# Four network blocks: gated mixing, convolutional FFN, attention and gated linear attention

A Trainium2 kernel in Tile, and a series of changes to it. Each change is traced through the code, then its result is given.

The kernel runs `block1_mix`, `ffn`, `attn2` and `gla` in turn on one core, with activations held as 128-partition tiles of the `g` tag (28 slots). Each gemm streams weight quads through `wquad`: a DMA fills a `raw` tile, ScalarE and VectorE split it into the parts `wh` and `wl`, and TensorE sums three products per chunk into PSUM tiles of tag `mm`; other PSUM work uses tag `ms`. `out_norm` projects, sums squares and returns the scaled result with its broadcast norm factor `pb`, and `resid` adds it to the residual and splits the sum into the next block's operands. `ahead` loads the first quads of the next block's gemm before `resid` begins. Tile derives every semaphore from the tile accesses and gives out slots tag by tag.

## The inputs

The reference program's inputs, by name, type and shape:

~~~text
x: float32 [1, 256, 2048]
rel_bias_table: float32 [32, 20]
w_in: float32 [1, 2048, 9984]
b_gate: float32 [1, 6144]
lam_q1: float32 [1, 64]
lam_k1: float32 [1, 64]
lam_q2: float32 [1, 64]
lam_k2: float32 [1, 64]
diff_subln_g: float32 [1, 128]
sinks: float32 [1, 8]
w_oa: float32 [1, 512, 2048]
w_ob: float32 [1, 512, 2048]
w_oc: float32 [1, 512, 2048]
w_out: float32 [1, 2048, 2048]
pre_mix_g: float32 [1, 2048]
post_mix_g: float32 [1, 2048]
pre_ffn_g: float32 [1, 2048]
post_ffn_g: float32 [1, 2048]
w_up: float32 [1, 2048, 11264]
conv_w: float32 [1, 3, 11264]
conv_b: float32 [1, 11264]
w_down: float32 [1, 5632, 2048]
meta_tokens_2: float32 [16, 2048]
pre_norm_2: float32 [2, 2048]
post_norm_2: float32 [2, 2048]
attn_w_in_2: float32 [1, 2048, 6144]
attn_q_norm_2: float32 [1, 128]
attn_k_norm_2: float32 [1, 128]
attn_w_out_2: float32 [1, 2048, 2048]
gla_w_in_2: float32 [1, 2048, 6176]
gla_gk_up_2: float32 [1, 2, 16, 1024]
gla_gk_bias_2: float32 [1, 2, 1024]
gla_o_norm_2: float32 [1, 512]
gla_w_out_2: float32 [1, 2048, 2048]
~~~

## The kernel

This version passes the check below. Parts that the changes do not touch are left out, as marked.

~~~python
import math
from contextlib import ExitStack
import numpy as np
import concourse.bass as bass
import concourse.tile as tile
from concourse import mybir
F32 = mybir.dt.float32
F32R = mybir.dt.float32r
AF = mybir.ActivationFunctionType
ALU = mybir.AluOpType
AX = mybir.AxisListType
PSUM = bass.MemoryType.PSUM
DRAM = bass.MemoryType.DRAM
P = 128
D = 2048
S = 256
NM = 16
T2 = S + NM
DFF = 5632
EPS = 1e-6
NEG = -1e30
NT1 = [(0, 128), (128, 128)]
NT2 = [(0, 128), (128, 128), (256, 16)]
_COLS = [
    ("pre_mix_g", 16), ("post_mix_g", 16), ("pre_ffn_g", 16), ("post_ffn_g", 16),
    ("pre_norm0", 16), ("post_norm0", 16), ("pre_norm1", 16), ("post_norm1", 16),
    ("b_gate", 48), ("conv_w0", 88), ("conv_w1", 88), ("conv_w2", 88), ("conv_b", 88),
    ("subln", 1), ("q_norm", 1), ("q_norm_s", 1), ("k_norm", 1), ("k_norm_s", 1), ("o_norm", 4),
]
COL = {}
# ... lines 31 to 34 left out
NCOL = _n
class Net:
    def __init__(self, tc, ctx, d, out):
        self.tc, self.nc, self.d, self.out = tc, tc.nc, d, out
        self.const = ctx.enter_context(tc.tile_pool(name="const", bufs=1))
        self.wp = ctx.enter_context(tc.tile_pool(name="wp", bufs=1))
        self.gp = ctx.enter_context(tc.tile_pool(name="gp", bufs=1))
        self.sm = ctx.enter_context(tc.tile_pool(name="sm", bufs=1))
        self.dr = ctx.enter_context(tc.tile_pool(name="dr", bufs=1, space=DRAM))
        self.alt = 0
        self.pre = {}
    def grp(self, T, name, dt=F32, n=4):
        return self.gp.tile([P, n, T], dt, tag="g", bufs=NG, name=name)
    def mm(self, name):
        return self.ps.tile([P, 512], F32, tag="mm", bufs=MMB, name=name)
    def ms(self, name):
        return self.ps.tile([P, 512], F32, tag="ms", bufs=8 - MMB, name=name)
    def small(self, shape, name, bufs=2, dt=F32):
        return self.sm.tile(shape, dt, tag=name, bufs=bufs, name=name)
    def temp(self, shape, name, bufs=2, dt=F32):
        return self.tmp.tile(shape, dt, tag=name, bufs=bufs, name=name)
    def col(self, name, i=0):
        c = COL[name] + i
        return self.cols[:, c:c + 1]
    def colb(self, name, i, n, T):
        c = COL[name] + i
        return self.cols[:, c:c + n, None].to_broadcast([P, n, T])
    def copy(self, out, in_):
        self.alt ^= 1
        if self.alt:
            self.nc.scalar.activation(out, in_, AF.Copy)
        else:
            self.nc.vector.tensor_copy(out, in_)
    def wquad(self, w, g, q, ncols=512, kc=4):
        if (w.name, g, q) in self.pre:
            return self.pre.pop((w.name, g, q))
        with self.tc.high_priority(offset=PRI):
            return self.wquad_(w, g, q, ncols, kc)
    def wquad_(self, w, g, q, ncols, kc):
        nc = self.nc
        raw = self.wp.tile([P, 4, 512], F32, tag="raw", bufs=RAWB, name="raw")
        nc.sync.dma_start(raw[:, :kc, :ncols], w[g, q].rearrange("p (k c) -> p k c", c=ncols))
        parts = []
        for j in range(0, kc, 2):
            wh = self.wp.tile([P, 2, 512], F32R, tag="wh", bufs=HLB, name="wh")
            wl = self.wp.tile([P, 2, 512], F32R, tag="wl", bufs=HLB, name="wl")
            r = raw[:, j:j + 2, :ncols]
            nc.scalar.activation(wh[:, :, :ncols], r, AF.Copy)
            nc.vector.tensor_sub(wl[:, :, :ncols], r, wh[:, :, :ncols].bitcast(F32))
            for i in range(2):
                parts.append((wh[:, i, :ncols], wl[:, i, :ncols]))
        return parts
    def ahead(self, w, g, n):
        for q in range(n):
            self.pre[w.name, g, q] = self.wquad_(w, g, q, 512, 4)
    def gemm(self, w, g, KQ, ah, al, T, ncols=512, t0=0, name="mm", kc=4):
        nc = self.nc
        nch = (ncols + P - 1) // P
        per = 2 if T == S else 1
        tiles = [self.mm(f"{name}{i}") for i in range((nch + per - 1) // per)]
        for q in range(KQ):
            for j, (wh, wl) in enumerate(self.wquad(w, g, q, ncols, kc)):
                h, l = ah[q][:, j, t0:t0 + T], al[q][:, j, t0:t0 + T]
                first, last = (q == 0 and j == 0), (q == KQ - 1 and j == kc - 1)
                for c in range(nch):
                    m = min(P, ncols - c * P)
                    o = tiles[c // per][:m, (c % per) * T:(c % per) * T + T]
                    end = last and (c % per == per - 1 or c == nch - 1)
                    cs = slice(c * P, c * P + m)
                    nc.tensor.matmul(o, wh[:, cs], h, start=first and c % per == 0, stop=False, skip_group_check=True)
                    nc.tensor.matmul(o, wh[:, cs], l, start=False, stop=False, skip_group_check=True)
                    nc.tensor.matmul(o, wl[:, cs], h, start=False, stop=end, skip_group_check=True)
        out = []
        for i, t in enumerate(tiles):
            n = min(per, nch - i * per)
            out.append((t[:, :n * T].rearrange("p (c t) -> p c t", t=T), i * per, n))
        return out
    def gemm_tok(self, w, g, KQ, ah, al, name="mt"):
        nc = self.nc
        tiles = [self.mm(f"{name}{i}") for i in range(2)]
        for q in range(KQ):
            for j, (wh, wl) in enumerate(self.wquad(w, g, q)):
                first, last = (q == 0 and j == 0), (q == KQ - 1 and j == 3)
                for t in range(2):
                    h, l = ah[q][:, j, t * P:t * P + P], al[q][:, j, t * P:t * P + P]
                    nc.tensor.matmul(tiles[t], h, wh, start=first, stop=False)
                    nc.tensor.matmul(tiles[t], l, wh, start=False, stop=False)
                    nc.tensor.matmul(tiles[t], h, wl, start=False, stop=last)
        return tiles
    def rcols(self, sq, toks, inv_d, name="rc"):
        return self.rcols_n([sq], toks, inv_d, name)
    def colsum(self, pc, sq, toks, first, last, i=0):
        n = len(toks)
        for j, (t0, m) in enumerate(toks):
            self.nc.tensor.matmul(pc[:m, i * n + j:i * n + j + 1], sq[:, t0:t0 + m], self.ones[:, 0:1],
                                  start=first and i == 0 and j == 0, stop=last, skip_group_check=True)
    def rcols_n(self, sqs, toks, inv_d, name):
        pc = self.ms("pc")
        for i, sq in enumerate(sqs):
            self.colsum(pc, sq, toks, True, True, i)
        return self.rpow(pc, len(sqs), toks, inv_d, name)
    def rpow(self, pc, k, toks, inv_d, name):
        nc = self.nc
        n = len(toks)
        c = self.small([P, 16], name + "c")
        full = n if toks[-1][1] == P else n - 1
        if full < n:
            nc.vector.memset(c[:, :n * k], 1.0)
        pv = pc[:, :n * k].rearrange("p (i j) -> p i j", j=n)
        cv = c[:, :n * k].rearrange("p (i j) -> p i j", j=n)
        nc.vector.tensor_scalar(cv[:, :, :full], pv[:, :, :full], inv_d, EPS, op0=ALU.mult, op1=ALU.add)
        if full < n:
            m = toks[-1][1]
            nc.vector.tensor_scalar(cv[:m, :, full:], pv[:m, :, full:], inv_d, EPS, op0=ALU.mult, op1=ALU.add)
        r = self.small([P, 16], name)
        nc.gpsimd.tensor_tensor(r[:, :n * k], c[:, :n * k], self.mhalf[:, :n * k], op=ALU.pow)
        return r
    def bcast(self, r, i0, toks, out):
        for j, (t0, m) in enumerate(toks):
            self.nc.tensor.matmul(out[:, t0:t0 + m], r[:m, i0 + j:i0 + j + 1].to_broadcast([m, P]), self.ident[:m, :m],
                                  start=True, stop=True)
    def rrow(self, sq, T, inv_d, name):
        toks = NT1 if T == S else NT2
        r = self.rcols(sq, toks, inv_d)
        pb = self.ms("pb")
        self.bcast(r, 0, toks, pb)
        R = self.small([P, T2], name, bufs=1)
        self.nc.vector.tensor_copy(R[:, :T], pb[:, :T])
        return R[:, :T], r
    def split(self, x, gname, gi, hi, lo, T, n=4):
        nc = self.nc
        for i in range(n):
            g = self.col(gname, gi + i)
            nc.scalar.activation(hi[:, i, :], x[:, i, :], AF.Copy, scale=g)
            nc.vector.scalar_tensor_tensor(lo[:, i, :], x[:, i, :], g, hi[:, i, :].bitcast(F32), op0=ALU.mult, op1=ALU.subtract)
    def sumsq(self, acc, x, T, first, n=4):
        nc = self.nc
        sq = self.grp(T, "sq")
        nc.scalar.activation(sq[:, :n, :T], x, AF.Square)
        for i in range(n):
            if first and i == 1:
                nc.gpsimd.tensor_add(acc, sq[:, 0, :T], sq[:, 1, :T])
            elif not first or i:
                nc.gpsimd.tensor_add(acc, acc, sq[:, i, :T])
    def out_norm(self, w, KQ, yh, yl, T, gname, name, nxt):
        nc = self.nc
        toks = NT1 if T == S else NT2
        acc = self.small([P, T2], "acc", bufs=2)[:, :T]
        zs = []
        for g in range(4):
            z = self.grp(T, f"{name}z{g}")
            zs.append(z)
            if g == 3:
                stat = self.ms("stat")
                self.colsum(stat, acc, toks, True, False)
            tiles = self.gemm(w, g, KQ, yh, yl, T, name=name)
            for b, (pv, c0, n) in enumerate(tiles):
                sq = self.small([P, 2, T2], "sqz", bufs=2)
                for i in range(n):
                    nc.scalar.activation(sq[:, i, :T], pv[:, i, :], AF.Square)
                    if g == 3:
                        self.colsum(stat, sq[:, i, :T], toks, False, c0 + i == 3)
                    elif g == 0 and c0 + i == 0:
                        nc.vector.tensor_copy(acc, sq[:, 0, :T])
                    else:
                        nc.vector.tensor_add(acc, acc, sq[:, i, :T])
                for i in range(n):
                    nc.vector.tensor_scalar(z[:, c0 + i, :], pv[:, i, :], self.col(gname, g * 4 + c0 + i), None, op0=ALU.mult)
        if nxt is not None:
            self.ahead(*nxt)
        r = self.rpow(stat, 1, toks, 1.0 / D, "rc")
        pb = self.ms("pb")
        self.bcast(r, 0, toks, pb)
        return zs, pb
    def resid(self, zs, pb, xs, T, gname, name):
        nc = self.nc
        hs, ls = [], []
        T1 = xs[0].shape[2]
        acc = self.small([P, T2], "acc", bufs=2)[:, :T1]
        R = self.small([P, T2], "Rz", bufs=1)[:, :T]
        nc.scalar.activation(R, pb[:, :T], AF.Copy)
        for g in range(4):
            z, x = zs[g], xs[g]
            hi, lo = self.grp(T1, f"{name}h{g}", F32R), self.grp(T1, f"{name}l{g}", F32R)
            step = 1 if g == 0 else 4
            for i in range(0, 4, step):
                zz = z[:, i:i + step, :T]
                nc.vector.tensor_mul(zz, zz, (R if g else pb[:, :T])[:, None, :].to_broadcast([P, step, T]))
                nc.vector.tensor_add(x[:, i:i + step, :T], x[:, i:i + step, :T], zz)
                for k in range(i, i + step):
                    gc = self.col(gname, g * 4 + k)
                    nc.scalar.activation(hi[:, k, :], x[:, k, :], AF.Copy, scale=gc)
                    nc.vector.scalar_tensor_tensor(lo[:, k, :], x[:, k, :], gc, hi[:, k, :].bitcast(F32), op0=ALU.mult, op1=ALU.subtract)
            hs.append(hi)
            ls.append(lo)
        for g in range(4):
            self.sumsq(acc, xs[g], T1, g == 0)
        Rn, rc = self.rrow(acc, T1, 1.0 / D, "Rn")
        return hs, ls, Rn, rc
    def evac(self, out, pv, R, n, T, scale=None):
        Rb = R[:, None, :T].to_broadcast([P, n, T])
        if scale is None:
            self.nc.vector.tensor_mul(out, pv, Rb)
        else:
            self.nc.vector.scalar_tensor_tensor(out, pv, scale, Rb, op0=ALU.mult, op1=ALU.mult)
    def consts(self):
        nc, d = self.nc, self.d
        self.cols = self.const.tile([P, NCOL], F32, name="cols")
        nc.gpsimd.dma_start(self.cols, d["cols"])
        self.ident = self.const.tile([P, P], F32, name="ident")
        nc.gpsimd.dma_start(self.ident, d["ident"])
        self.ones = self.const.tile([P, 1], F32, name="ones")
        nc.vector.memset(self.ones, 1.0)
        self.mhalf = self.const.tile([P, 16], F32, name="mhalf")
        nc.vector.memset(self.mhalf, -0.5)
    def bias_rows(self):
        nc, d = self.nc, self.d
        W = 384
        tab = self.gp.tile([32, 20], F32, tag="g", bufs=NG, name="tab")
        oh = self.gp.tile([32, W], F32, tag="g", bufs=NG, name="oh")
        mk = self.gp.tile([20, W], F32, tag="g", bufs=NG, name="mk")
# ... lines 256 to 261 left out
        rows = self.dr.tile([20, W], F32, name="rows")
        nc.gpsimd.dma_start(rows, mk)
        skew = self.dr.tile([20, P * (W + 1)], F32, name="skew")
# ... lines 265 to 267 left out
    def bias_tile(self, h0):
        W = 384
        t = self.grp(S, f"bias{h0}")
        sk = self.skew[h0:h0 + 4, :P * W].rearrange("h (p w) -> p h w", w=W)[:, :, P - 1:P - 1 + S]
        self.nc.gpsimd.dma_start(t, sk)
        return t
    def softmax4(self, maps, sinks=None):
        nc = self.nc
        E = self.temp([P, 4, 384], "E", bufs=2)
# ... lines 277 to 304 left out
    def scaled(self, E, ri, i):
        for t, sl in ((0, slice(0, 256)), (1, slice(256, 384))):
            c = 2 * i + t
            self.nc.vector.tensor_scalar(E[:, i, sl], E[:, i, sl], ri[:, c:c + 1], None, op0=ALU.mult)
    def pv(self, pr, v, out):
        nc = self.nc
        pt = self.ms("pt")
        nc.tensor.transpose(pt[:, 0:128], pr[:, 256:384], self.ident)
        nc.tensor.transpose(pt[:, 128:256], pr[:, 0:128], self.ident)
        nc.tensor.transpose(pt[:, 256:384], pr[:, 128:256], self.ident)
        pts = self.temp([P, 384], "pts", bufs=2)
        self.copy(pts, pt[:, :384])
        nc.tensor.matmul(out[:, 0:256], v[:, 0, :], pts[:, 0:256], start=True, stop=False)
        nc.tensor.matmul(out[:, 128:256], v[:, 1, :], pts[:, 256:384], start=False, stop=True)
    def to_parts(self, x, name, T=S):
        hi, lo = self.grp(T, name + "h", F32R), self.grp(T, name + "l", F32R)
        return hi, lo
    def put_parts(self, x, hi, lo):
        self.nc.scalar.activation(hi, x, AF.Copy)
        self.nc.vector.tensor_sub(lo, x, hi.bitcast(F32))
    def block1_mix(self):
# ... lines 326 to 357 left out
        nc.gpsimd.dma_start(snk, d["sinks"].partition_broadcast(P))
        def proj(gi, name, scale=None, ncols=512):
            t = self.grp(S, name)
            for pv, c0, n in self.gemm(w_in, gi, 4, ah, al, S, name=name) if ncols == 512 else \
                    self.gemm(d["w_in_b"], 0, 4, ah, al, S, ncols=ncols, name=name):
                self.evac(t[:, c0:c0 + n, :], pv, R, n, S, scale)
            return t
        def proj_tok(gi, name):
            v = self.gp.tile([P, 2, 512], F32, tag="g", bufs=NG, name=name)
            for t, pt in enumerate(self.gemm_tok(w_in, gi, 4, ah, al, name)):
                nc.vector.tensor_scalar(v[:, t, :], pt, rc[:, t:t + 1], None, op0=ALU.mult)
            return v
# ... lines 370 to 417 left out
        vb = self.gp.tile([P, 2, P], F32, tag="g", bufs=NG, name="vb")
# ... lines 419 to 432 left out
        for b, (w_o, yh, yl) in enumerate(((d["w_oa"], yah, yal), (d["w_ob"], ybh, ybl), (d["w_oc"], ych, ycl))):
            for g in range(4):
                th = self.temp([P, 4, S], "th")
                for pv, c0, n in self.gemm(w_in, 7 + 4 * b + g, 4, ah, al, S, name="gate"):
                    self.evac(th[:, c0:c0 + n, :], pv, R, n, S)
                    for i in range(n):
                        c = c0 + i
                        nc.scalar.activation(th[:, c, :], th[:, c, :], AF.Tanh, bias=hb[:, 16 * b + 4 * g + c:16 * b + 4 * g + c + 1],
                                             scale=0.5)
                if b == 0:
                    mix[g] = self.grp(S, f"mix{g}")
                for pv, c0, n in self.gemm(w_o, g, 1, [yh], [yl], S, name="wo"):
                    thv, mv = th[:, c0:c0 + n, :], mix[g][:, c0:c0 + n, :]
                    dst = mv if b == 0 else thv
                    nc.vector.scalar_tensor_tensor(dst, thv, 1.0, pv, op0=ALU.add, op1=ALU.mult)
                    if b:
                        nc.vector.tensor_add(mv, mv, thv)
        mh, ml = [], []
        for g in range(4):
            hi, lo = self.grp(S, f"mh{g}", F32R), self.grp(S, f"ml{g}", F32R)
            nc.scalar.activation(hi, mix[g], AF.Copy, scale=0.5)
            nc.vector.scalar_tensor_tensor(lo, mix[g], 0.5, hi.bitcast(F32), op0=ALU.mult, op1=ALU.subtract)
            mh.append(hi)
            ml.append(lo)
        dump(self, "mix", mh, ml)
        xs = self.unstash(d["x"], "xr")
        zs, pb = self.out_norm(d["w_out"], 4, mh, ml, S, "post_mix_g", "wout", (d["w_up"], 0, 2))
        return zs, pb, xs
    def stash(self, xs, name):
        t = self.dr.tile([P, 16, xs[0].shape[2]], F32, name=name)
        for g in range(4):
            self.nc.gpsimd.dma_start(t[:, 4 * g:4 * g + 4, :], xs[g])
        return t
    def unstash(self, t, name, meta=None):
        xs = []
        T = t.shape[2]
        for g in range(4):
            x = self.grp(T if meta is None else T2, f"{name}{g}")
            self.nc.gpsimd.dma_start(x[:, :, :T], t[:, 4 * g:4 * g + 4, :])
            if meta is not None:
                self.nc.gpsimd.dma_start(x[:, :, T:], meta[:, 4 * g:4 * g + 4, :])
            xs.append(x)
        return xs
    def ffn(self, zs, pb, xs):
        nc, d = self.nc, self.d
        ah, al, R, _ = self.resid(zs, pb, xs, S, "pre_ffn_g", "f")
        dump(self, "x1", xs)
        x1 = self.stash(xs, "x1")
        fh, fl = [], []
        def conv(gi, c_base, name):
            u = self.temp([P, 4, S + 2], "u")
            nc.vector.memset(u[:, :, 0:2], 0.0)
            t = self.temp([P, 4, S], "cv", bufs=3)
            for pv, c0, n in self.gemm(d["w_up"], gi, 4, ah, al, S, name=name):
                self.evac(u[:, c0:c0 + n, 2:], pv, R, n, S)
                for c in range(c0, c0 + n):
                    k = c_base + c
                    nc.vector.tensor_scalar(t[:, c, :], u[:, c, 2:], self.col("conv_w2", k), self.col("conv_b", k),
                                            op0=ALU.mult, op1=ALU.add)
                    nc.vector.scalar_tensor_tensor(t[:, c, :], u[:, c, 1:S + 1], self.col("conv_w1", k), t[:, c, :],
                                                   op0=ALU.mult, op1=ALU.add)
                    nc.vector.scalar_tensor_tensor(t[:, c, :], u[:, c, 0:S], self.col("conv_w0", k), t[:, c, :],
                                                   op0=ALU.mult, op1=ALU.add)
            return t
        for i in range(11):
            gt = conv(2 * i, 4 * i, "gt")
            nc.scalar.activation(gt, gt, AF.Gelu_apprx_tanh)
            vl = conv(2 * i + 1, 44 + 4 * i, "vl")
            nc.vector.tensor_mul(gt, gt, vl)
            hi, lo = self.grp(S, f"fh{i}", F32R), self.grp(S, f"fl{i}", F32R)
            self.put_parts(gt, hi, lo)
            fh.append(hi)
            fl.append(lo)
        dump(self, "act", fh, fl)
        xs = self.unstash(x1, "x1r", d["meta"])
        zs, pb = self.out_norm(d["w_down"], 11, fh, fl, S, "post_ffn_g", "wdn", (d["attn_w_in"], 4, 2))
        return zs, pb, xs
    def attn2(self, zs, pb, xs):
        nc, d = self.nc, self.d
        ah, al, R, _ = self.resid(zs, pb, xs, S, "pre_norm0", "a")
        dump(self, "h0", xs)
        h0 = self.stash(xs, "h0")
        w = d["attn_w_in"]
        rope = self.grp(T2, "rope", n=2)
        nc.gpsimd.dma_start(rope, d["rope"])
        tabs = {}
        for n in ("q", "k"):
            t = self.temp([P, 2, T2], "rope" + n, bufs=1)
            nc.vector.tensor_scalar(t[:, 0], rope[:, 0], self.col(n + "_norm"), None, op0=ALU.mult)
            nc.vector.tensor_scalar(t[:, 1], rope[:, 1], self.col(n + "_norm_s"), None, op0=ALU.mult)
            tabs[n] = t
        def proj(gi, name):
            t = self.grp(T2, name)
            for pv, c0, n in self.gemm(w, gi, 4, ah, al, T2, name=name):
                self.evac(t[:, c0:c0 + n, :], pv, R, n, T2)
            return t
        def rotated(x, n, name):
            sq = self.grp(T2, name + "sq")
            nc.scalar.activation(sq, x, AF.Square)
            rot = self.grp(T2, name + "rot")
            for a, b in ((0, 32), (32, 0), (64, 96), (96, 64)):
                nc.gpsimd.dma_start(rot[a:a + 32], x[b:b + 32])
            t = tabs[n]
            nc.vector.tensor_mul(rot, rot, t[:, None, 1, :].to_broadcast([P, 4, T2]))
            nc.vector.tensor_mul(x, x, t[:, None, 0, :].to_broadcast([P, 4, T2]))
            nc.vector.tensor_add(x, x, rot)
            return sq
        ks, vs = [], []
        for i in range(2):
# ... lines 542 to 544 left out
            for c in range(4):
                pb = self.ms("pb")
                self.bcast(rk, 3 * c, NT2, pb)
                nc.vector.tensor_mul(k[:, c, :], k[:, c, :], pb[:, :T2])
            ks.append(k)
        dump(self, "k0", ks)
        vt = [self.gp.tile([P, 2, 512], F32, tag="g", bufs=NG, name=f"vt{t}") for t in range(3)]
        for i in range(2):
            v = proj(6 + i, f"v{i}")
            for t, (t0, m) in enumerate(NT2):
                pt = self.ms("pt")
                for c in range(4):
                    nc.tensor.transpose(pt[:m, c * P:(c + 1) * P], v[:, c, t0:t0 + m], self.ident)
                self.copy(vt[t][:m, i], pt[:m])
        os = []
        smeta = None
        for i in range(4):
            q = proj(i, f"q{i}")
            sq = rotated(q, "q", f"q{i}")
            rq = self.rcols_n([sq[:, c, :] for c in range(4)], NT1, 1.0 / P, "rq")
            qs = self.temp([P, 8], "qs")
            nc.vector.tensor_scalar(qs, rq[:, :8], P ** -0.5, None, op0=ALU.mult)
            if i % 2 == 0:
                smeta = self.ms("smeta")
            qm = self.temp([P, 2, 4 * NM], "qm")
            nc.vector.tensor_copy(qm[:, 0].rearrange("p (h t) -> p h t", h=4), q[:, :, S:T2])
            nc.vector.tensor_copy(qm[:, 1].rearrange("p (h t) -> p h t", h=4), sq[:, :, S:T2])
            for j in range(2):
                r0 = 64 * (i % 2) + 32 * j
                nc.tensor.matmul(smeta[r0:r0 + 32, 0:T2], qm[:, 0, 32 * j:32 * j + 32], ks[i // 2][:, 2 * (i % 2) + j, :],
                                 start=True, stop=True)
                nc.tensor.matmul(smeta[r0:r0 + 32, T2:T2 + 1], qm[:, 1, 32 * j:32 * j + 32], self.ones, start=True, stop=True)
            o = self.grp(T2, f"o{i}")
            os.append(o)
            for j in range(2):
                g = 2 * i + j
                k = ks[g // 4][:, g % 4, :]
                E = self.temp([P, 4, T2], "E")
                mx, sums = self.temp([P, 4], "mx"), self.temp([P, 4], "sums")
                sps = []
                for a in range(4):
                    sp = self.ms("sp")
                    nc.tensor.matmul(sp[:, :T2], q[:, 2 * j + a // 2, (a % 2) * P:(a % 2) * P + P], k, start=True, stop=True)
                    nc.vector.reduce_max(mx[:, a:a + 1], sp[:, :T2], axis=AX.X)
                    nc.vector.scalar_tensor_tensor(mx[:, a:a + 1], mx[:, a:a + 1], -1.0, qs[:, 4 * j + a:4 * j + a + 1],
                                                   op0=ALU.mult, op1=ALU.mult)
                    nc.scalar.activation(E[:, a, :], sp[:, :T2], AF.Exp, bias=mx[:, a:a + 1], scale=qs[:, 4 * j + a:4 * j + a + 1],
                                         accum_out=sums[:, a:a + 1])
                ri = self.temp([P, 4], "ri")
# ... lines 594 to 617 left out
            E = self.temp([P, 4, T2], "E")
# ... lines 619 to 623 left out
            nc.vector.scalar_tensor_tensor(mc[:, 2:3], mc[:, 2:3], -1.0, mc[:, 1:2], op0=ALU.mult, op1=ALU.mult)
            nc.scalar.activation(E[:, 0, :], smeta[:, :T2], AF.Exp, bias=mc[:, 2:3], scale=mc[:, 1:2], accum_out=mc[:, 3:4])
            nc.vector.reciprocal(mc[:, 4:5], mc[:, 3:4])
            nc.vector.tensor_scalar(E[:, 0, :], E[:, 0, :], mc[:, 4:5], None, op0=ALU.mult)
            pt = self.ms("pt")
            for b, (t0, m) in enumerate(NT2):
                nc.tensor.transpose(pt[:m, b * P:(b + 1) * P], E[:, 0, t0:t0 + m], self.ident)
            pts = self.temp([P, 512], "pts")
            self.copy(pts[:, 0:256], pt[:, 0:256])
            self.copy(pts[:16, 256:384], pt[:16, 256:384])
            po = self.ms("po")
            for a in range(4):
                g = 2 * (i - 1) + a
                cs = slice((g % 4) * P, (g % 4) * P + P)
                for b, (t0, m) in enumerate(NT2):
                    nc.tensor.matmul(po[:, 32 * a:32 * a + 32], vt[b][:m, g // 4, cs], pts[:m, b * P + 32 * a:b * P + 32 * a + 32],
                                     start=b == 0, stop=b == 2)
            for a in range(2):
                self.copy(os[i - 1 + a][:, :, S:T2], po[:, 64 * a:64 * a + 64].rearrange("p (h t) -> p h t", h=4))
        yh, yl = self.gated(os, w, 8, ah, al, R, T2)
        dump(self, "y0", yh, yl)
        xs = self.unstash(h0, "h0r")
        zs, pb = self.out_norm(d["attn_w_out"], 4, yh, yl, T2, "post_norm0", "wao", (d["gla_w_in"], 2, 2))
        return zs, pb, xs
    def gated(self, os, w, gi, ah, al, R, T):
        nc = self.nc
        yh, yl = [], []
        for i, o in enumerate(os):
            for pv, c0, n in self.gemm(w, gi + i, 4, ah, al, T, name="gate"):
                z = self.temp([P, n, T], "sz")
                s = self.temp([P, n, T], "ss", bufs=1)
                self.evac(z, pv, R, n, T)
                nc.scalar.activation(s, z, AF.Tanh, scale=0.5)
                nc.vector.scalar_tensor_tensor(s, s, 1.0, z, op0=ALU.add, op1=ALU.mult)
                ov = o[:, c0:c0 + n, :]
                nc.vector.scalar_tensor_tensor(ov, ov, 0.5, s, op0=ALU.mult, op1=ALU.mult)
            hi, lo = self.grp(T, f"yh{i}", F32R), self.grp(T, f"yl{i}", F32R)
            self.put_parts(o, hi, lo)
            yh.append(hi)
            yl.append(lo)
        return yh, yl
    def gla(self, zs, pb, xs):
        nc, d = self.nc, self.d
        ah, al, R, _ = self.resid(zs, pb, xs, T2, "pre_norm1", "g")
        dump(self, "h1", xs)
        h1 = self.stash([x[:, :, :S] for x in xs], "h1")
        w = d["gla_w_in"]
        tri = self.gp.tile([P, 6, P], F32, tag="g", bufs=NG, name="tri")
        nc.gpsimd.dma_start(tri, d["tri"])
        tri16 = self.temp([16, 16], "tri16", bufs=1)
        nc.gpsimd.dma_start(tri16, d["tri16"])
        le = self.temp([P, P], "le", bufs=1, dt=mybir.dt.int32)
        nc.gpsimd.dma_start(le, d["le"])
        up = self.gp.tile([33, 2, 512], F32, tag="g", bufs=NG, name="up0")
        up1 = self.gp.tile([33, 2, 512], F32, tag="g", bufs=NG, name="up1")
        ups = (up, up1)
        for i in range(2):
            nc.gpsimd.dma_start(ups[i], d["gk_up"][i].rearrange("r (a c) -> r a c", a=2))
        def keys(i):
            t = self.grp(T2, f"k{i}")
            for pv, c0, n in self.gemm(w, 2 + i, 4, ah, al, T2, name="k"):
                self.evac(t[:, c0:c0 + n, :], pv, R, n, T2)
            return t
        ks = [keys(0)]
        lr = self.temp([33, T2], "lr", bufs=1)
        nc.vector.memset(lr[32:33, :], 1.0)
        (pv, _, _), = self.gemm(d["gla_w_lr"], 0, 4, ah, al, T2, ncols=32, name="lr")
        nc.vector.tensor_mul(lr[0:32, :], pv[:32, 0, :], R[:32, :T2])
        def log_gate(i, t0, m, name):
            g = self.gp.tile([P, 2, 512], F32, tag="g", bufs=NG, name=name)
            e = self.gp.tile([P, 2, 512], F32, tag="g", bufs=NG, name=name + "e")
            for a in range(2):
                pz = self.ms("pz")
                nc.tensor.matmul(pz[:m], lr[:, t0:t0 + m], ups[i][:, a, :], start=True, stop=True)
                nc.scalar.activation(e[:m, a], pz[:m], AF.Abs)
                nc.vector.tensor_scalar(g[:m, a], pz[:m], 0.0, None, op0=ALU.min)
            nc.scalar.activation(e[:m], e[:m], AF.Exp, scale=-1.0)
            nc.scalar.activation(e[:m], e[:m], AF.Ln, bias=1.0)
            nc.vector.tensor_sub(g[:m], g[:m], e[:m])
            return g.rearrange("p a c -> p (a c)")
        gf = [log_gate(0, 0, P, "gf0"), log_gate(0, P, P, "gf1")]
        gm = log_gate(0, S, NM, "gm")
        gb = [log_gate(1, 0, P, "gb0"), log_gate(1, P, P, "gb1")]
        ks.append(keys(1))
        qs = []
        for i in range(2):
            t = self.grp(S, f"q{i}")
            for pv, c0, n in self.gemm(w, i, 4, ah, al, S, name="q"):
                self.evac(t[:, c0:c0 + n, :], pv, R, n, S, 1.0 / 16.0)
            qs.append(t)
        at = []
        for h in range(4):
            dec = []
            for c in (2 * h, 2 * h + 1):
                cs = slice(c * P, c * P + P)
                q, k = qs[c // 4][:, c % 4, :], ks[c // 4][:, c % 4, :]
                p0, p1, pb = self.ms("p0"), self.ms("p1"), self.ms("pbk")
                nc.tensor.matmul(p0[:, 0:384], gf[0][:, cs], tri[:, 0:3, :], start=True, stop=True)
                nc.tensor.matmul(p0[:, 384:400], gm[:16, cs], tri16, start=True, stop=True)
# ... lines 723 to 740 left out
                def two(x, y, n):
                    v = x.rearrange("p (a t) -> p a t", a=n)
                    nc.vector.tensor_mul(v, v, y[:, None, :].to_broadcast([P, n, P]))
# ... lines 744 to 757 left out
            def two_chunks(out, kk, qq):
                for i, e in enumerate(dec):
                    nc.tensor.matmul(out, kk(e), qq(e), start=i == 0, stop=i == 1)
# ... lines 761 to 767 left out
            a0 = self.gp.tile([P, 3, S], F32, tag="g", bufs=NG, name=f"a{h}")
# ... lines 769 to 778 left out
        for h in range(4):
# ... lines 780 to 783 left out
            vts = self.gp.tile([P, 2, 512], F32, tag="g", bufs=NG, name=f"vt{h}")
# ... lines 785 to 794 left out
            for b in range(2):
# ... lines 796 to 806 left out
                if b == 0:
                    nc.vector.tensor_add(acc, sq[:, 0, :S], sq[:, 1, :S])
                else:
                    nc.vector.tensor_add(acc, acc, sq[:, 0, :S])
                    nc.vector.tensor_add(acc, acc, sq[:, 1, :S])
            r = self.rcols(acc, NT1, 1.0 / 512)
            pb = self.ms("pb")
            self.bcast(r, 0, NT1, pb)
            for c in range(4):
                nc.vector.scalar_tensor_tensor(o[:, c, :], o[:, c, :], self.col("o_norm", c), pb[:, :S], op0=ALU.mult, op1=ALU.mult)
            os.append(o)
        yh, yl = self.gated(os, w, 8, ah, al, R, S)
        dump(self, "y1", yh, yl)
        xs = self.unstash(h1, "h1r")
        zs, pb = self.out_norm(d["gla_w_out"], 4, yh, yl, S, "post_norm1", "wgo", None)
        for g in range(4):
            zz = zs[g]
            nc.vector.tensor_mul(zz, zz, pb[:, None, :S].to_broadcast([P, 4, S]))
            nc.vector.tensor_add(zz, zz, xs[g])
            nc.sync.dma_start(self.out[:, 4 * g:4 * g + 4, :], zz)
NG = 28
MMB = 4
PRI = 400
TLS = True
RAWB = 3
HLB = 3
DUMP = None
def dump(net, name, hi, lo=None):
    if DUMP is None or name not in DUMP:
        return
    hi = hi if isinstance(hi, list) else [hi]
    lo = lo if isinstance(lo, list) or lo is None else [lo]
    T = hi[0].shape[2]
    o = net.nc.dram_tensor("dump_" + name, [P, 4 * len(hi), T], F32, kind="ExternalOutput").ap()
    for g, h in enumerate(hi):
        t = net.sm.tile([P, 4, T], F32, tag="dump", bufs=1, name="dump")
        if lo is None:
            net.nc.vector.tensor_copy(t, h)
        else:
            net.nc.vector.tensor_add(t, h.bitcast(F32), lo[g].bitcast(F32))
        net.nc.sync.dma_start(o[:, 4 * g:4 * g + 4, :], t)
def body(ctx, tc, d, out):
    net = Net(tc, ctx, d, out)
    net.consts()
    with tc.tile_pool(name="ps", bufs=1, space=PSUM) as net.ps:
        with tc.tile_pool(name="t1", bufs=1) as net.tmp:
            r = net.block1_mix()
        if STOP == 1:
            return
        with tc.tile_pool(name="t2", bufs=1) as net.tmp:
            r = net.ffn(*r)
        if STOP == 2:
            return
        with tc.tile_pool(name="t3", bufs=1) as net.tmp:
            r = net.attn2(*r)
        if STOP == 3:
            return
        with tc.tile_pool(name="t4", bufs=1) as net.tmp:
            net.gla(*r)
STOP = 0
def _groups(w, cols=512, kc=4):
    K, N = w.shape
    w = w.reshape(K // (P * kc), kc, P, N // cols, cols)
    return np.ascontiguousarray(w.transpose(3, 0, 2, 1, 4)).reshape(N // cols, K // (P * kc), P, kc * cols)
def _by_chunk(v):
    return np.asarray(v).reshape(-1, P).T
def _layout(inputs):
# ... lines 874 to 884 left out
    m["w_oc"] = _groups(a["w_oc"][0])
    m["w_out"] = _groups(a["w_out"][0])
    wu = _groups(a["w_up"][0])
    m["w_up"] = np.ascontiguousarray(wu.reshape(2, 11, *wu.shape[1:]).swapaxes(0, 1)).reshape(wu.shape)
# ... lines 889 to 945 left out
def build(m):
    import concourse.bacc as bacc
    nc = bacc.Bacc("TRN2", target_bir_lowering=False, num_devices=1)
    d = {}
    for name, v in m.items():
        d[name] = nc.dram_tensor(f"in_{name}_dram", v.shape, mybir.dt.from_np(v.dtype), kind="ExternalInput").ap()
    out = nc.dram_tensor("out_0_dram", (P, 16, S), F32, kind="ExternalOutput").ap()
    with tile.TileContext(nc, schedule_with_timeline_sim=TLS) as tc, ExitStack() as ctx:
        body(ctx, tc, d, out)
    return nc
def kernel(**inputs):
    from concourse.bass_utils import run_bass_kernel_spmd as _run
    m = _layout(inputs)
    nc = build(m)
    r = _run(nc, [{f"in_{k}_dram": v for k, v in m.items()}], core_ids=[0])
    y = r.results[0]["out_0_dram"]
    return np.ascontiguousarray(y.transpose(1, 0, 2).reshape(D, S).T)[None]
~~~

## The check

Each version is built for the chip and then run in the instruction-level simulator with its race detector on. The run must end, and the outputs must be finite and agree with the reference within bounds. A version can fail by a data race (a PSUM bank conflict among them), a semaphore race, a deadlock, NaN or inf, wrong values, a read of memory that it has not written, or a refusal by the build. The simulator fills memory that was never written with NaN and refuses most reads of bytes that still belong to an earlier tile. Tile gives a tile its slot at its first write; tiles of one tag take their slots in the order in which the code first writes them, while other ready work may be reordered; a deadlock over slots is found when the kernel is built.

## Change 1, to the kernel above

~~~diff
--- before.py
+++ after.py
@@ -855,12 +855,16 @@
             return
         with tc.tile_pool(name="t2", bufs=1) as net.tmp:
             r = net.ffn(*r)
-        if STOP == 2:
-            return
+    if STOP == 2:
+        return
+    with tc.tile_pool(name="ps2", bufs=1, space=PSUM) as ps:
+        net.ps, net.n_mm, net.n_ms = ps, 4, 3
         with tc.tile_pool(name="t3", bufs=1) as net.tmp:
             r = net.attn2(*r)
         if STOP == 3:
             return
+    with tc.tile_pool(name="ps3", bufs=1, space=PSUM) as ps:
+        net.ps, net.n_mm, net.n_ms = ps, 4, 4
         with tc.tile_pool(name="t4", bufs=1) as net.tmp:
             net.gla(*r)
 STOP = 0
~~~

The single PSUM pool is split into three, one for `block1_mix` and `ffn`, one for `attn2` and one for `gla`, with `net.n_mm` and `net.n_ms` set for the last two. Two things are to be checked: whether the `mm` and `ms` tags fit the eight banks in each pool, and whether `pb` keeps its data until `resid` reads it after its pool has closed.

`mm` and `ms` take their counts from module constants: `bufs=MMB` is 4 and `bufs=8 - MMB` is 4. No line reads `n_mm` or `n_ms`, so the value 3 has no effect. A tile is `[P, 512]` F32, 2 KiB per partition, which is one of the eight banks that the Trainium skill describes in "PSUM — Partial Sum Buffer". Each pool takes 4 + 4 = 8 banks, and the three `with` blocks are siblings, so no two are open at once.

The `pb` of `ffn` is written by `bcast` in pool `ps` and read in `attn2` by `nc.scalar.activation(R, pb[:, :T], AF.Copy)` and the four group 0 `tensor_mul` calls. Tile releases a tile after all its accessors, and it schedules only when the `TileContext` is left, so these reads count although the block has closed, and a `ps2` tile on that bank waits for them.

The reads need `zs`, written in `out_norm`, and SBUF outputs, but no `ps2` tile, so no circle forms. The first `ps2` tile in the code, `pc`, is written from `acc`, which depends on them through `xs`. In `gla` the `pb` from `ps2` has the same readers, and they need no `ps3` tile.

Verdict: it passes the check.

Result: the version passed the check.

## Change 2, to the kernel above

~~~diff
--- before.py
+++ after.py
@@ -679,12 +679,6 @@
         ups = (up, up1)
         for i in range(2):
             nc.gpsimd.dma_start(ups[i], d["gk_up"][i].rearrange("r (a c) -> r a c", a=2))
-        def keys(i):
-            t = self.grp(T2, f"k{i}")
-            for pv, c0, n in self.gemm(w, 2 + i, 4, ah, al, T2, name="k"):
-                self.evac(t[:, c0:c0 + n, :], pv, R, n, T2)
-            return t
-        ks = [keys(0)]
         lr = self.temp([33, T2], "lr", bufs=1)
         nc.vector.memset(lr[32:33, :], 1.0)
         (pv, _, _), = self.gemm(d["gla_w_lr"], 0, 4, ah, al, T2, ncols=32, name="lr")
@@ -704,7 +698,12 @@
         gf = [log_gate(0, 0, P, "gf0"), log_gate(0, P, P, "gf1")]
         gm = log_gate(0, S, NM, "gm")
         gb = [log_gate(1, 0, P, "gb0"), log_gate(1, P, P, "gb1")]
-        ks.append(keys(1))
+        ks = []
+        for i in range(2):
+            t = self.grp(T2, f"k{i}")
+            for pv, c0, n in self.gemm(w, 2 + i, 4, ah, al, T2, name="k"):
+                self.evac(t[:, c0:c0 + n, :], pv, R, n, T2)
+            ks.append(t)
         qs = []
         for i in range(2):
             t = self.grp(S, f"q{i}")
~~~

The gemm and evacuation of `keys(0)` in `gla` are moved to follow the low-rank gemm and the `log_gate` calls, where those of `keys(1)` already stood. Two things are to be checked: whether the `gla_w_lr` gemm can get `wh`, `wl` and `mm` slots while the quads prefetched by `ahead` await the key gemm, and whether the `g` slots suffice with the gate tiles written before the `k` tiles.

`out_norm` in `attn2` calls `ahead` with `(d["gla_w_in"], 2, 2)`: two quads, each of one `raw`, two `wh` and two `wl` tiles. With `HLB = 3`, quad 0 takes two `wh` slots, quad 1's first half takes the third, and quad 1's second `wh` waits. The last readers of the three held tiles are the group 2 key matmuls, which now follow the `gla_w_lr` gemm in the code.

Tiles of one tag are first written in code order. The key gemm's `mm` tiles therefore wait for the low-rank tile `lr0`. `lr0` needs a low-rank `wh`, which stands behind quad 1's second `wh`, and that one needs a slot that only the key matmuls free. The circle is closed. `raw` stops as well: quad 1 and low-rank quads 0 and 1 hold its three slots, and low-rank quad 2 waits.

The `g` tag carries eight `hi` and `lo` tiles, `tri`, `up0`, `up1`, five gates and two `k` tiles, 18 of 28, beside short-lived `e` tiles. It is not short; the weight slots deadlock the build.

Verdict: it deadlocks.

Result: the version deadlocked.

~~~text
DeadlockException: Deadlock detected!
Tile raw_20476 (needed by I-20477, InstDMACopy from kernel.py::76) is waiting for a slot of tag 'raw' (without tag= or offset=, a tile's tag is its name) of pool 'wp' (bufs=3); all of that tag's slots are held by raw_20294, raw_20432, raw_20454.
Tile wh_20300 (needed by I-20302, InstActivation from kernel.py::82) is waiting for a slot of tag 'wh' (without tag= or offset=, a tile's tag is its name) of pool 'wp' (bufs=3); all of that tag's slots are held by wh_20286, wh_20290, wh_20296.
If the tiles on a line above must be live at the same time, raise bufs= for their tag or give some of them another tag.
  line 958, in kernel: nc = build(m)
  line 952, in build: with tile.TileContext(nc, schedule_with_timeline_sim=TLS) as tc, ExitStack() as ctx:
~~~

## Change 3, to the kernel above

~~~diff
--- before.py
+++ after.py
@@ -704,7 +704,12 @@
         gf = [log_gate(0, 0, P, "gf0"), log_gate(0, P, P, "gf1")]
         gm = log_gate(0, S, NM, "gm")
         gb = [log_gate(1, 0, P, "gb0"), log_gate(1, P, P, "gb1")]
-        ks.append(keys(1))
+        ks = []
+        for i in range(2):
+            t = self.grp(T2, f"k{i}")
+            for pv, c0, n in self.gemm(w, 2 + i, 4, ah, al, T2, name="k"):
+                self.evac(t[:, c0:c0 + n, :], pv, R, n, T2)
+            ks.append(t)
         qs = []
         for i in range(2):
             t = self.grp(S, f"q{i}")
~~~

After the gates, `gla` now rebuilds `ks` with a loop that computes both key groups, while the earlier `keys(0)` call stays in place. Two things are to be checked: whether the `k0` tile written by the first `keys(0)` gives back its `g` slot without any reader, and whether the second gemm of group 2 gets fresh weights once `self.pre` has been popped.

The first `keys(0)` runs with T = 272, so `per` is 1 and four `evac` calls write its tile. `ks = []` then drops it with no reader. Tile releases a tile after all its accessors, which here are those four writes alone, so the slot returns after the last of them. Even counting this tile, `g` carries eight `hi` and `lo` tiles, `tri`, `up0`, `up1`, five gates and three `k` tiles: 19 of 28, beside short-lived `e` tiles.

`self.pre` holds quads 0 and 1 of group 2. The first gemm pops both and gets quads 2 and 3 from `wquad_`. In the second gemm no `(w.name, g, q)` is found, so `wquad` calls `wquad_` four times, and each call loads a new `raw` tile from the same `w[g, q]`.

Weight tiles are thus written in the order first group 2, `gla_w_lr`, second group 2, group 3, and the `mm` tiles follow that same order. Every waiting tile stands behind tiles whose matmuls come earlier, the prefetched quads included. `ah`, `al` and `R` are unchanged, so `ks[0]` holds the same keys.

Verdict: it passes the check.

Result: the version passed the check.

## Change 4, to the kernel above

~~~diff
--- before.py
+++ after.py
@@ -198,38 +198,28 @@
                         nc.vector.tensor_copy(acc, sq[:, 0, :T])
                     else:
                         nc.vector.tensor_add(acc, acc, sq[:, i, :T])
-                for i in range(n):
-                    nc.vector.tensor_scalar(z[:, c0 + i, :], pv[:, i, :], self.col(gname, g * 4 + c0 + i), None, op0=ALU.mult)
-        if nxt is not None:
-            self.ahead(*nxt)
-        r = self.rpow(stat, 1, toks, 1.0 / D, "rc")
-        pb = self.ms("pb")
-        self.bcast(r, 0, toks, pb)
-        return zs, pb
-    def resid(self, zs, pb, xs, T, gname, name):
+        R, _ = self.rrow(acc, T, 1.0 / D, "Rz")
+        return zs, R
+    def resid(self, zs, R, xs, T, gname, name):
         nc = self.nc
         hs, ls = [], []
-        T1 = xs[0].shape[2]
-        acc = self.small([P, T2], "acc", bufs=2)[:, :T1]
-        R = self.small([P, T2], "Rz", bufs=1)[:, :T]
-        nc.scalar.activation(R, pb[:, :T], AF.Copy)
+        acc = self.small([P, T2], "acc", bufs=2)
         for g in range(4):
             z, x = zs[g], xs[g]
-            hi, lo = self.grp(T1, f"{name}h{g}", F32R), self.grp(T1, f"{name}l{g}", F32R)
+            hi, lo = self.grp(x.shape[2], f"{name}h{g}", F32R), self.grp(x.shape[2], f"{name}l{g}", F32R)
             step = 1 if g == 0 else 4
             for i in range(0, 4, step):
                 zz = z[:, i:i + step, :T]
-                nc.vector.tensor_mul(zz, zz, (R if g else pb[:, :T])[:, None, :].to_broadcast([P, step, T]))
+                nc.vector.tensor_mul(zz, zz, R[:, None, :].to_broadcast([P, step, T]))
                 nc.vector.tensor_add(x[:, i:i + step, :T], x[:, i:i + step, :T], zz)
                 for k in range(i, i + step):
                     gc = self.col(gname, g * 4 + k)
                     nc.scalar.activation(hi[:, k, :], x[:, k, :], AF.Copy, scale=gc)
                     nc.vector.scalar_tensor_tensor(lo[:, k, :], x[:, k, :], gc, hi[:, k, :].bitcast(F32), op0=ALU.mult, op1=ALU.subtract)
+            self.sumsq(acc[:, :x.shape[2]], x, x.shape[2], g == 0)
             hs.append(hi)
             ls.append(lo)
-        for g in range(4):
-            self.sumsq(acc, xs[g], T1, g == 0)
-        Rn, rc = self.rrow(acc, T1, 1.0 / D, "Rn")
+        Rn, rc = self.rrow(acc[:, :xs[0].shape[2]], xs[0].shape[2], 1.0 / D, "Rn")
         return hs, ls, Rn, rc
     def evac(self, out, pv, R, n, T, scale=None):
         Rb = R[:, None, :T].to_broadcast([P, n, T])
~~~

`out_norm` now ends with `rrow` on `acc` and returns `R`, without the `tensor_scalar` loop and the `ahead` call, and `resid` takes `R` and sums squares per group. Two things are to be checked: whether `acc` holds the squares of all four groups when `rrow` reads it, and whether every `z` tile is written before `resid` and `gla` read it.

In the `out_norm` loop, groups 0 to 2 add their squares to `acc`, while the branch `if g == 3:` sends the last group's squares to `stat` through `colsum`. `stat` now has no reader, and `rrow(acc, T, 1.0 / D, "Rz")` sums 12 of 16 chunks but divides by 2048. The norm factor is wrong. This raises nothing when it runs; only the comparison of the outputs can show it.

`z = self.grp(T, f"{name}z{g}")` writes nothing. The writer was the `tensor_scalar` from `pv` into `z[:, c0 + i, :]`, which the diff removes, so the gemm results reach only `AF.Square`. `zs` comes back as four unwritten tiles.

The first use is in `ffn`, where `resid` takes `woutz0` and runs `nc.vector.tensor_mul(zz, zz, ...)`. That in-place multiply is the tile's first write, so the slot is given there, and its input is what an earlier `g` tile left in those bytes. The simulator refuses the read. It comes before any output is compared, so this fault is met first. A chip would carry the stale bytes into `x`.

Verdict: it reads memory that it has not written, or goes out of bounds.

Result: the version read memory that it had not written, or went out of bounds.

~~~text
RuntimeError: Attempt to read data for sbuf tensor woutz0_6009 (id: 609) accessed memory that's potentially conflicting with
  - ybl_1541 (line 47, 
~~~

## Change 5, to the kernel above

~~~diff
--- before.py
+++ after.py
@@ -43,6 +43,7 @@
         self.dr = ctx.enter_context(tc.tile_pool(name="dr", bufs=1, space=DRAM))
         self.alt = 0
         self.pre = {}
+        self.floor = 0
     def grp(self, T, name, dt=F32, n=4):
         return self.gp.tile([P, n, T], dt, tag="g", bufs=NG, name=name)
     def mm(self, name):
@@ -68,7 +69,7 @@
     def wquad(self, w, g, q, ncols=512, kc=4):
         if (w.name, g, q) in self.pre:
             return self.pre.pop((w.name, g, q))
-        with self.tc.high_priority(offset=PRI):
+        with self.tc.high_priority(offset=max(0, min(PRI, self.tc.cur_priority - self.floor))):
             return self.wquad_(w, g, q, ncols, kc)
     def wquad_(self, w, g, q, ncols, kc):
         nc = self.nc
@@ -181,6 +182,10 @@
         toks = NT1 if T == S else NT2
         acc = self.small([P, T2], "acc", bufs=2)[:, :T]
         zs = []
+        def gained(z, g, tiles):
+            for pv, c0, n in tiles:
+                for i in range(n):
+                    nc.vector.tensor_scalar(z[:, c0 + i, :], pv[:, i, :], self.col(gname, g * 4 + c0 + i), None, op0=ALU.mult)
         for g in range(4):
             z = self.grp(T, f"{name}z{g}")
             zs.append(z)
@@ -188,7 +193,7 @@
                 stat = self.ms("stat")
                 self.colsum(stat, acc, toks, True, False)
             tiles = self.gemm(w, g, KQ, yh, yl, T, name=name)
-            for b, (pv, c0, n) in enumerate(tiles):
+            for pv, c0, n in tiles:
                 sq = self.small([P, 2, T2], "sqz", bufs=2)
                 for i in range(n):
                     nc.scalar.activation(sq[:, i, :T], pv[:, i, :], AF.Square)
@@ -198,13 +203,15 @@
                         nc.vector.tensor_copy(acc, sq[:, 0, :T])
                     else:
                         nc.vector.tensor_add(acc, acc, sq[:, i, :T])
-                for i in range(n):
-                    nc.vector.tensor_scalar(z[:, c0 + i, :], pv[:, i, :], self.col(gname, g * 4 + c0 + i), None, op0=ALU.mult)
-        if nxt is not None:
-            self.ahead(*nxt)
+            if g < 3:
+                gained(z, g, tiles)
         r = self.rpow(stat, 1, toks, 1.0 / D, "rc")
         pb = self.ms("pb")
         self.bcast(r, 0, toks, pb)
+        gained(zs[3], 3, tiles)
+        self.floor = self.tc.cur_priority
+        if nxt is not None:
+            self.ahead(*nxt)
         return zs, pb
     def resid(self, zs, pb, xs, T, gname, name):
         nc = self.nc
@@ -213,20 +220,23 @@
         acc = self.small([P, T2], "acc", bufs=2)[:, :T1]
         R = self.small([P, T2], "Rz", bufs=1)[:, :T]
         nc.scalar.activation(R, pb[:, :T], AF.Copy)
+        keep = self.tc.keep_in_program_order
         for g in range(4):
-            z, x = zs[g], xs[g]
-            hi, lo = self.grp(T1, f"{name}h{g}", F32R), self.grp(T1, f"{name}l{g}", F32R)
-            step = 1 if g == 0 else 4
-            for i in range(0, 4, step):
-                zz = z[:, i:i + step, :T]
-                nc.vector.tensor_mul(zz, zz, (R if g else pb[:, :T])[:, None, :].to_broadcast([P, step, T]))
-                nc.vector.tensor_add(x[:, i:i + step, :T], x[:, i:i + step, :T], zz)
-                for k in range(i, i + step):
-                    gc = self.col(gname, g * 4 + k)
-                    nc.scalar.activation(hi[:, k, :], x[:, k, :], AF.Copy, scale=gc)
-                    nc.vector.scalar_tensor_tensor(lo[:, k, :], x[:, k, :], gc, hi[:, k, :].bitcast(F32), op0=ALU.mult, op1=ALU.subtract)
-            hs.append(hi)
-            ls.append(lo)
+            hs.append(self.grp(T1, f"{name}h{g}", F32R))
+            ls.append(self.grp(T1, f"{name}l{g}", F32R))
+        def low(c):
+            g, k = divmod(c, 4)
+            keep(nc.vector.scalar_tensor_tensor(ls[g][:, k, :], xs[g][:, k, :], self.col(gname, c), hs[g][:, k, :].bitcast(F32),
+                                                op0=ALU.mult, op1=ALU.subtract))
+        for c in range(16):
+            g, k = divmod(c, 4)
+            zz, x = zs[g][:, k, :T], xs[g][:, k, :]
+            keep(nc.vector.tensor_mul(zz, zz, R if g else pb[:, :T]))
+            (nc.vector if c < POOLC else nc.gpsimd).tensor_add(x[:, :T], x[:, :T], zz)
+            nc.scalar.activation(hs[g][:, k, :], x, AF.Copy, scale=self.col(gname, c))
+            if c:
+                low(c - 1)
+        low(15)
         for g in range(4):
             self.sumsq(acc, xs[g], T1, g == 0)
         Rn, rc = self.rrow(acc, T1, 1.0 / D, "Rn")
@@ -456,7 +466,7 @@
             ml.append(lo)
         dump(self, "mix", mh, ml)
         xs = self.unstash(d["x"], "xr")
-        zs, pb = self.out_norm(d["w_out"], 4, mh, ml, S, "post_mix_g", "wout", (d["w_up"], 0, 2))
+        zs, pb = self.out_norm(d["w_out"], 4, mh, ml, S, "post_mix_g", "wout", (d["w_up"], 0, 1))
         return zs, pb, xs
     def stash(self, xs, name):
         t = self.dr.tile([P, 16, xs[0].shape[2]], F32, name=name)
@@ -505,7 +515,7 @@
             fl.append(lo)
         dump(self, "act", fh, fl)
         xs = self.unstash(x1, "x1r", d["meta"])
-        zs, pb = self.out_norm(d["w_down"], 11, fh, fl, S, "post_ffn_g", "wdn", (d["attn_w_in"], 4, 2))
+        zs, pb = self.out_norm(d["w_down"], 11, fh, fl, S, "post_ffn_g", "wdn", (d["attn_w_in"], 4, 1))
         return zs, pb, xs
     def attn2(self, zs, pb, xs):
         nc, d = self.nc, self.d
@@ -643,7 +653,7 @@
         yh, yl = self.gated(os, w, 8, ah, al, R, T2)
         dump(self, "y0", yh, yl)
         xs = self.unstash(h0, "h0r")
-        zs, pb = self.out_norm(d["attn_w_out"], 4, yh, yl, T2, "post_norm0", "wao", (d["gla_w_in"], 2, 2))
+        zs, pb = self.out_norm(d["attn_w_out"], 4, yh, yl, T2, "post_norm0", "wao", (d["gla_w_in"], 2, 1))
         return zs, pb, xs
     def gated(self, os, w, gi, ah, al, R, T):
         nc = self.nc
@@ -826,6 +836,7 @@
             nc.sync.dma_start(self.out[:, 4 * g:4 * g + 4, :], zz)
 NG = 28
 MMB = 4
+POOLC = 4
 PRI = 400
 TLS = True
 RAWB = 3
~~~

`wquad` priority is bounded by `self.floor`, the last group's gain and a shorter `ahead` follow the norm, and `resid` runs per chunk with some adds on GpSimd. Two things are to be checked: whether the order `keep` fixes between the multiplies and `low` agrees with data and `g` slot dependencies, and whether `raw`, `wh` and `wl` slots still come free in order under the bounded priority.

`keep` receives multiply 0, multiply 1, `low(0)`, multiply 2, `low(1)`, up to `low(15)`. `low(c)` needs the add and the activation of chunk c, both behind multiply c, and no multiply reads what a `low` writes. GpSimd adds only SBUF operands; `pb` stays with VectorE and ScalarE.

The `g` order is `hs[0]`, `ls[0]`, `hs[1]` and on, and `resid` holds four `z`, four `x` and eight parts, 16 of 28. In `w_down`, 22 inputs, four `x` and two `z` fill all 28. The third `z` waits for group 3 matmuls to release inputs; these use the other two of four `mm` slots and need no kept instruction.

`ahead` now takes one quad: one `raw`, two `wh`, two `wl`, all within three slots. Priority only chooses among ready work, so these tags keep code order. `conv(0, ...)` on `w_up` and later `keys(0)` on `gla_w_in` pop their quad first, so reading order matches slot order. `gained(zs[3], 3, tiles)` precedes `ahead`, needs no weight tile, and frees the last `mm` tiles.

Verdict: it passes the check.

Result: the version passed the check.

## Change 6, on top of change 1

~~~diff
--- before.py
+++ after.py
@@ -46,9 +46,9 @@
     def grp(self, T, name, dt=F32, n=4):
         return self.gp.tile([P, n, T], dt, tag="g", bufs=NG, name=name)
     def mm(self, name):
-        return self.ps.tile([P, 512], F32, tag="mm", bufs=MMB, name=name)
+        return self.ps.tile([P, 512], F32, tag="mm", bufs=self.n_mm, name=name)
     def ms(self, name):
-        return self.ps.tile([P, 512], F32, tag="ms", bufs=8 - MMB, name=name)
+        return self.ps.tile([P, 512], F32, tag="ms", bufs=self.n_ms, name=name)
     def small(self, shape, name, bufs=2, dt=F32):
         return self.sm.tile(shape, dt, tag=name, bufs=bufs, name=name)
     def temp(self, shape, name, bufs=2, dt=F32):
@@ -565,7 +565,7 @@
             qs = self.temp([P, 8], "qs")
             nc.vector.tensor_scalar(qs, rq[:, :8], P ** -0.5, None, op0=ALU.mult)
             if i % 2 == 0:
-                smeta = self.ms("smeta")
+                smeta = self.ps.tile([P, 512], F32, tag="sm2", bufs=1, name="smeta")
             qm = self.temp([P, 2, 4 * NM], "qm")
             nc.vector.tensor_copy(qm[:, 0].rearrange("p (h t) -> p h t", h=4), q[:, :, S:T2])
             nc.vector.tensor_copy(qm[:, 1].rearrange("p (h t) -> p h t", h=4), sq[:, :, S:T2])
@@ -679,12 +679,6 @@
         ups = (up, up1)
         for i in range(2):
             nc.gpsimd.dma_start(ups[i], d["gk_up"][i].rearrange("r (a c) -> r a c", a=2))
-        def keys(i):
-            t = self.grp(T2, f"k{i}")
-            for pv, c0, n in self.gemm(w, 2 + i, 4, ah, al, T2, name="k"):
-                self.evac(t[:, c0:c0 + n, :], pv, R, n, T2)
-            return t
-        ks = [keys(0)]
         lr = self.temp([33, T2], "lr", bufs=1)
         nc.vector.memset(lr[32:33, :], 1.0)
         (pv, _, _), = self.gemm(d["gla_w_lr"], 0, 4, ah, al, T2, ncols=32, name="lr")
@@ -704,7 +698,12 @@
         gf = [log_gate(0, 0, P, "gf0"), log_gate(0, P, P, "gf1")]
         gm = log_gate(0, S, NM, "gm")
         gb = [log_gate(1, 0, P, "gb0"), log_gate(1, P, P, "gb1")]
-        ks.append(keys(1))
+        ks = []
+        for i in range(2):
+            t = self.grp(T2, f"k{i}")
+            for pv, c0, n in self.gemm(w, 2 + i, 4, ah, al, T2, name="k"):
+                self.evac(t[:, c0:c0 + n, :], pv, R, n, T2)
+            ks.append(t)
         qs = []
         for i in range(2):
             t = self.grp(S, f"q{i}")
@@ -848,7 +847,8 @@
 def body(ctx, tc, d, out):
     net = Net(tc, ctx, d, out)
     net.consts()
-    with tc.tile_pool(name="ps", bufs=1, space=PSUM) as net.ps:
+    with tc.tile_pool(name="ps", bufs=1, space=PSUM) as ps:
+        net.ps, net.n_mm, net.n_ms = ps, 4, 4
         with tc.tile_pool(name="t1", bufs=1) as net.tmp:
             r = net.block1_mix()
         if STOP == 1:
~~~

The `mm` and `ms` buffer counts now come from `n_mm` and `n_ms`, `smeta` gets its own tag `sm2`, and both key gemms in `gla` follow the gates. Two things are to be checked: whether `attn2` can run with three `ms` slots and one `sm2` slot, and whether the `gla_w_lr` gemm can get `wh` and `wl` slots while prefetched key quads are unread.

Pool `ps2` now holds four `mm`, three `ms` and one `sm2` tile, 8 banks; `ps` and `ps3` hold 4 + 4. In the version it starts from, `smeta` occupied one of four `ms` slots while its pair of `i` ran, which left three for `pc`, `pt`, `sp`, `ptm` and `po`. Three remain. One `sm2` slot serves, because `smeta` is created only at even `i` and the Exp read of one pair needs nothing from the next.

`ahead` for `(d["gla_w_in"], 2, 2)` wants four `wh` tiles, and `HLB` is 3. Quad 0 holds two slots, quad 1's first half holds one, and quad 1's second `wh` waits for a group 2 key matmul. Those matmuls now follow the `gla_w_lr` gemm, and their `mm` tiles may be first written only after `lr0`. `lr0` needs a low-rank `wh`, which is behind the waiting `wh` in its tag. Each waits on the next, in a circle.

`raw` fills too: quad 1 and low-rank quads 0 and 1 hold three of three, and low-rank quad 2 waits. The build deadlocks.

Verdict: it deadlocks.

Result: the version deadlocked.

~~~text
DeadlockException: Deadlock detected!
Tile raw_20484 (needed by I-20485, InstDMACopy from kernel.py::76) is waiting for a slot of tag 'raw' (without tag= or offset=, a tile's tag is its name) of pool 'wp' (bufs=3); all of that tag's slots are held by raw_20298, raw_20440, raw_20462.
Tile wh_20304 (needed by I-20306, InstActivation from kernel.py::82) is waiting for a slot of tag 'wh' (without tag= or offset=, a tile's tag is its name) of pool 'wp' (bufs=3); all of that tag's slots are held by wh_20290, wh_20294, wh_20300.
If the tiles on a line above must be live at the same time, raise bufs= for their tag or give some of them another tag.
  line 963, in kernel: nc = build(m)
  line 957, in build: with tile.TileContext(nc, schedule_with_timeline_sim=TLS) as tc, ExitStack() as ctx:
~~~
